# A change to a kernel

A Trainium2 kernel in raw Bass. Each change is traced through the code before it is run; then its result is given, and at the end why.

## The inputs

From the reference program:

~~~python
D_MODEL = 1024
BATCH = 1
SEQ = 512
DEPTH = 2
GRID_W = 64
CTX_LEN = 256
N_MIXERS = 2
NORM_EPS = 1e-6
MLA_HEADS = 8
QK_NOPE = 128
QK_ROPE = 64
V_DIM = 128
Q_LORA = 256
KV_LORA = 128
MLA_WIDTH = MLA_HEADS * V_DIM
MLA_IN_WIDTH = Q_LORA + KV_LORA + QK_ROPE + MLA_WIDTH
ROPE_AXIS_DIM = QK_ROPE // 2
ROPE_THETA = 10000.0
Q_BLOCK = 128
FOURIER_WIDTH = D_MODEL
FOURIER_GROUPS = 8
FOURIER_GROUP_DIM = FOURIER_WIDTH // FOURIER_GROUPS
N_MLA_LAYERS = (DEPTH + 1) // 2
N_FOURIER_LAYERS = DEPTH // 2
ADA_STD = 0.5 * D_MODEL ** -0.5
DEPTH_2 = 1
MOBA_HEADS = 8
MOBA_HEAD_DIM = 64
MOBA_BLOCK = 256
MOBA_TOPK = 3
MOBA_Q_CHUNK = 32
GLA_HEADS = 4
GLA_DK = D_MODEL // 2 // GLA_HEADS
GLA_DV = D_MODEL // GLA_HEADS
GLA_GATE_RANK = 16
GLA_GATE_TAU = 16.0
GLA_CHUNK = 64
T5_BUCKETS = 32
T5_MAX_DIST = 128
D_FF = 4 * D_MODEL
EPS = 1e-6
MOBA_WIDTH = MOBA_HEADS * MOBA_HEAD_DIM
GLA_K_WIDTH = GLA_HEADS * GLA_DK
GLA_V_WIDTH = GLA_HEADS * GLA_DV
D_IN = sum(IN_SPLIT_SIZES)
def setup_inputs(seed=0):
    out = dict(first_inputs(seed))
    for name, value in second_inputs(seed + 1).items():
        if name != "x":
            out[name + "_2"] = value
    return out
def setup_inputs(seed=0):
    import zlib
    import numpy as np
    out = dict(_drawn_inputs(seed))
    spreads = {}
    factors = {'ctx': 7.263,
     'norm_g': 8.0,
     'b_ada': 3.451,
     'mla_g_qa': 8.0,
     'mla_g_kva': 8.0,
     'moba_q_norm_g_2': 8.0,
     'moba_k_norm_g_2': 8.0,
     'gla_gate_bias_2': 4.037,
     'gla_out_norm_g_2': 3.493,
     't5_bias_2': 3.232}
    for name, (base, spread) in spreads.items():
        noise = np.random.default_rng([zlib.crc32(name.encode()), seed]).standard_normal(out[name].shape)
        drawn = base * np.exp(spread * noise) if base else spread * noise
        out[name] = jnp.asarray(drawn.astype(out[name].dtype))
    for name, factor in factors.items():
        out[name] = (out[name] * factor).astype(out[name].dtype)
    return out
~~~

## The kernel

This version passes the check below. Parts that the changes do not touch are left out, as marked.

~~~python
import math
from contextlib import ExitStack
import numpy as np
import concourse.bass as bass
from concourse import mybir
P = 128
T = 512
TC = 256
TK = T + TC
D = 1024
KC = D // P
TT = T // P
# ... lines 13 to 24 left out
MD = 64
# ... lines 26 to 35 left out
A0, G1, HD, MO, FG, FZ, FO, MV, MK, MS, BM, GK, GG, BG, WO, FF = (
# ... lines 37 to 39 left out
ROW = {}
# ... lines 41 to 64 left out
    norm = 1.0 / math.sqrt(T * GROUP)
# ... lines 66 to 82 left out
        self.sem, self.base, self.k = sem, 0, 0
# ... lines 84 to 92 left out
def build(nc, d):
# ... lines 94 to 98 left out
    with ctx:
        KB = 1024
        BASE = 16512
        def at(name, kb, shape, dt=f32):
            return nc.alloc_sbuf_tensor_at(name, shape, dt, offset=BASE + int(kb * KB))
        def sem(name):
            return ctx.enter_context(nc.semaphore(name))
# ... lines 106 to 115 left out
        IDENT = at("ident", 152, [P, P])
# ... lines 117 to 119 left out
        ONES = at("ones", 153, [P, P])
        COLS = at("cols", 153.5, [P, P])
        ADAL = [at(f"ada_lat{n}", 154 + 0.125 * n, [P, 24]) for n in range(2)]
        ADAC = at("ada_ctx", 154.25, [P, 16])
        MULL = [at(f"mul_lat{n}", 154.375 + 0.0625 * n, [P, KC]) for n in range(2)]
        MULC = at("mul_ctx", 154.5, [P, KC])
        CACT = at("c_act", 154.5625, [P, KC, 2])
        ACC2 = at("gained_sq_sum", 204, [P, T])
        RSC = at("row_rstd", 154.6875, [P, 8])
        NMAX = at("neg_max", 154.75, [P, 4])
        PSUM_ = at("prob_sum", 154.8125, [P, 4])
        EPST = at("eps", 154.875, [P, 1])
        QGAIN = at("q_gain", 154.90625, [P, 1])
        DUMMY = at("dummy", 154.9375, [P, 2])
# ... lines 134 to 137 left out
        E = at("stage", 164, [P, 2, T])
        UCH = at("uc_hi", 88, [P, KC, TC], f32r)
# ... lines 140 to 145 stand in the diff
        AQ = [AD[0], AD[1], at("ada_w2", 32, [P, KC, T]), AB[1]]
        AACC = [at("ada_sum0", 156, [P, T]), at("ada_sum1", 158, [P, T]), at("ada_sum2", 204, [P, T])]
        VROWS = at("vec_rows", 168, [NROWS, P])
        JUNK = at("junk", 170, [P, D])
        CTOK = at("ctx_tok", 174, [P, TC // P, D])
# ... lines 151 to 167 left out
        COS, SIN = at("cos", 200, [P, T]), at("sin", 202, [P, T])
# ... lines 169 to 216 left out
        def bank(b, n=T, o=0):
            return PB[:, b * T + o:b * T + o + n]
# ... lines 219 to 227 left out
        hi_done = sem("w_hi_done")
# ... lines 229 to 237 left out
        ones_set = sem("ones_set")
# ... lines 239 to 241 left out
        ada_mm = sem("ada_multiplied")
        s_adaq, ada_used = [s_adaw[0], s_adaw[1], sem("ada_loaded2"), sem("ada_loaded3")], sem("ada_used")
        x_t = sem("x_transposed")
        x_copied = sem("x_copied")
# ... lines 246 to 252 stand in the diff
        bias_row = sem("bias_row_done")
        bias_out = sem("bias_stored")
# ... lines 255 to 266 left out
        norm = {k: sem(f"norm_{k}") for k in ("h", "sq", "acc", "ss", "sqrt", "rstd", "e", "hi", "lo")}
# ... lines 268 to 285 left out
        s_mask = sem("mask_loaded")
# ... lines 287 to 312 left out
            return t0 + j if i is None else per * i + (t0 + j)
        def u_stage(c):
# ... lines 315 to 322 stand in the diff
        TURNED, ROPED, NOPED, K_LAT, K_CTX, O_LAT = 5, 1, 0, 2, 3, 4
        first_units = (ROPED, NOPED, K_LAT, K_CTX)
# ... lines 325 to 328 left out
        def unit_out(j, u):
            if u == TURNED:
                return PB[:, 2 * T:2 * T + TK]
            if u == K_CTX:
                return bank(0 if j else 7, TC)
# ... lines 334 to 350 left out
        def _(sp):
            def ada_weights(q):
                return d["w_ada"][q // 6, :, (q % 6) * T:(q % 6 + 1) * T].rearrange("(k p) n -> p k n", p=P)
            sp.dma_start(IDENT[:], d["identity"]).then_inc(s_const, 16)
            sp.dma_start(XTOK[:], d["x"].rearrange("(m p) n -> p m n", p=P)).then_inc(s_x, 16)
            sp.dma_start(AQ[0][:], ada_weights(0)).then_inc(s_adaq[0], 16)
# ... lines 357 to 359 left out
            for q in range(1, 4):
                sp.dma_start(AQ[q][:], ada_weights(q)).then_inc(s_adaq[q], 16)
            def load_tile(t0, i, j, src, k, per=4):
                if t0 or j >= 2:
                    sp.wait_ge(lo_done, tile_no(t0 - 1, i, j, per))
                sp.dma_start(RAW[:, j % 2, :].rearrange("p (k n) -> p k n", k=k), src.rearrange("(k p) n -> p k n", p=P))\
                    .then_inc(raw_full[j % 2], 16)
# ... lines 367 to 372 left out
            def load(t0, n, w, c0):
                if n == 1:
                    for j in range(4):
                        load_tile(t0, None, j, w[:, c0 + j * P:c0 + (j + 1) * P], KC)
                else:
                    with sp.Fori(0, n) as i:
                        for j in range(4):
                            load_tile(t0, i, j, w[:, bass.ds(4 * P * i + (c0 + j * P), P)], KC)
            def gate_tile(r):
                c0 = QL + KVL + ROPE + r * P
                load_tile(G1 + r - r % 4, None, r % 4, d["mla_w_in"][:, c0:c0 + P], KC)
# ... lines 384 to 391 stand in the diff
            load_tile(A0, None, 2, d["mla_w_in"][:, 2 * P:3 * P], KC)
            sp.wait_ge(ada_mm, 1)
            gate_load(0)
            key_rope_tile()
            sp.wait_ge(row_ss, TT + 1)
            sp.wait_ge(x_t, KC)
            gate_load(1)
            gate_tile(0)
            gate_tile(1)
# ... lines 401 to 403 left out
            gate_tile(2)
            gate_tile(3)
            sp.wait_ge(tile_done, 4)
            gate_load(2)
# ... lines 408 to 420 stand in the diff
                cols = RAW[:, slot, 0:512].rearrange("p (k n) -> p k n", k=2)
                up = d["mla_w_qup"][:, 192 * h:192 * (h + 1)].rearrange("(k p) n -> p k n", p=P)
# ... lines 423 to 425 left out
                    sp.dma_start(cols[:, :, NOPE + ROPE:256], pair).then_inc(kv_raw[slot], 16)
                sp.dma_start(cols[:, :, 0:192], up).then_inc(raw_full[slot], 16)
            for h in range(HEADS):
# ... lines 429 to 439 stand in the diff
            w = d["w_in_2"]
# ... lines 441 to 444 left out
            for t0, c0 in ((MV, 2 * mw), (MK, mw)):
                for j in range(4):
                    load_tile(t0, None, j, w[2 * P * j:2 * P * (j + 1), c0:c0 + T], 2)
# ... lines 448 to 454 left out
            sp.dma_start(CMASK[:], d["chunk_causal"]).then_inc(s_mask, 16)
            low = 3 * mw + 2 * kw + vw
            sp.dma_start(LWR[:], w[:, low:low + P].rearrange("(k p) n -> p k n", p=P)).then_inc(s_mask, 16)
            sp.dma_start(GUP[:], d["gla_gate_up_2"]).then_inc(s_mask, 16)
# ... lines 459 to 479 left out
            for m in range(2 * TT):
                sp.wait_ge(out_c, m + 1)
                half = slice((m // TT) * T, (m // TT + 1) * T)
                sp.dma_start(d["out"][(m % TT) * P:(m % TT + 1) * P, half], OUT[:, m % TT, half]).then_inc(out_s, 16)
            sp.wait_ge(out_s, 16 * 2 * TT)
        @block.gpsimd
        def _(pool):
            def split_lo(t0, i, j, per=4):
                pool.wait_ge(hi_done, tile_no(t0 + 1, i, j, per))
                pool.tensor_tensor(WL[:, j, :], RAW[:, j % 2, :], f(WH[:, j, :]), ALU.subtract).then_inc(lo_done, 1)
            def clear_sum(n):
                pool.memset(ACC[:, 0:T // 2], 0.0).then_inc(norm["acc"], 1)
                pool.memset(ACC[:, T // 2:T], 0.0).then_inc(norm["acc"], 1)
                pool.wait_ge(norm["acc"], so_far(n, "acc") + 2)
            def add_square(n, c, slot):
                pool.wait_ge(norm["sq"], so_far(n, "sq") + c + 1)
                pool.wait_ge(norm["acc"], so_far(n, "acc") + c + 2)
                pool.tensor_tensor(ACC[:], ACC[:], SQ[:, slot, :], ALU.add).then_inc(norm["acc"], 1)
# ... lines 498 to 504 left out
            def head_lo(h):
                pool.wait_ge(hi_done, HD + h + 1)
# ... lines 507 to 512 left out
            def add_half_square(n, cols):
                pool.wait_ge(norm["sq"], n + 1)
                pool.wait_ge(norm["acc"], n + 2)
                pool.tensor_tensor(ACC[:, cols], ACC[:, cols], SQ[:, n % 2, cols], ALU.add).then_inc(norm["acc"], 1)
            for j in range(4):
                add_square(0, j, j % 2)
                pool.wait_ge(norm["h"], j + 1)
                split_lo(MO + 4, None, j)
# ... lines 521 to 529 left out
            with pool.Fori(0, 2) as i:
# ... lines 531 to 537 stand in the diff
                for j in range(4):
# ... lines 539 to 541 left out
                    pool.tensor_tensor(ACC2[:], ACC2[:], E[:, j % 2, :], ALU.add).then_inc(s2_acc, 1)
# ... lines 543 to 579 left out
        def _(act):
            def split_hi(t0, i, j, per=4):
                act.wait_ge(raw_full[j % 2], raw_count(t0, i, j, per))
                act.activation(WH[:, j, :], RAW[:, j % 2, :], ACT.Copy).then_inc(hi_done, 1)
            for name, rows in VECS:
                src = d[name]
                if name in ("q_norm", "k_norm"):
                    for n in range(2):
# ... lines 588 to 593 stand in the diff
            for c in range(4):
                x_copy(c)
            act.wait_ge(cols_done, 1)
            for n in range(2):
                act.activation(CACT[:, :, n], COLS[:, 8 * n:8 * n + 8], ACT.Silu).then_inc(cact_done, 1)
# ... lines 599 to 601 left out
            for m in range(TT):
                if m >= 1:
                    act.wait_ge(row_ss, m)
                act.activation(JUNK[:], XTOK[:, m, :], ACT.Square, accum_out=RSC[:, m:m + 1]).then_inc(row_ss, 1)
# ... lines 606 to 611 stand in the diff
                act.wait_ge(u0_e, c + 1)
# ... lines 613 to 618 stand in the diff
                act.activation(JUNK[:], CTOK[:, m, :], ACT.Square, accum_out=RSC[:, TT + m:TT + m + 1]).then_inc(row_ss, 1)
            act.wait_ge(row_ss, 7)
# ... lines 621 to 626 stand in the diff
            for c in range(KC):
                act.wait_ge(u0_e, KC + c + 1)
                act.activation(UCH[:, c, :], E[:, c % 2, 0:TC], ACT.Copy).then_inc(u0_hi, 1)
            for j in range(4):
# ... lines 631 to 634 left out
                elif j == 2:
                    act.wait_ge(a_ss, 2)
                    act.activation(CK[:, 0:TC], bank(4, TC), ACT.Copy)
                    act.activation(SQ[:, 1, 0:TC], bank(4, TC), ACT.Square).then_inc(a_sq, 1)
                    act.activation(SQ[:, 0, :], bank(2), ACT.Square).then_inc(a_sq, 1)
                    act.activation(CK[:, TC:TK], bank(2), ACT.Copy).then_inc(a_raw, 1)
                else:
                    act.activation(KP[:, 0:TC], bank(5, TC), ACT.Copy).then_inc(a_raw, 1)
                split_hi(G1, None, j)
                if j == 2:
                    act.activation(RQ[:], bank(6), ACT.Sqrt, scale=1.0 / QL, bias=EPST[:]).then_inc(a_sqrt, 1)
            act.wait_ge(a_ss, 4)
            act.activation(RKV[:, 0:TC], bank(4, TC, TC), ACT.Sqrt, scale=1.0 / KVL, bias=EPST[:])
            act.activation(RKV[:, TC:TK], bank(6), ACT.Sqrt, scale=1.0 / KVL, bias=EPST[:]).then_inc(a_sqrt, 1)
            def head_hi(h):
                act.wait_ge(kv_raw[h % 2], 16 * (h // 2 + 2) if h % 2 else 32 * (h // 2 + 1))
                act.wait_ge(raw_full[h % 2], raw_count(HD, None, h))
                act.activation(WH[:, h % 4, 0:768], RAW[:, h % 2, 0:768], ACT.Copy).then_inc(hi_done, 1)
            act.wait_ge(ada_used, 2)
# ... lines 654 to 869 left out
            def query_hi(p):
                act.activation(QH[p][:], bank(q_bank(p)), ACT.Copy, scale=QGAIN[:]).then_inc(q_hi, 1)
            def query_roots(p):
                act.wait_ge(q_ss, p // 2 + 1)
                act.activation(QR[:, p:p + 2, :, :], bank(q_sum_bank(p), 16).rearrange("p (a k n) -> p a k n", a=2, n=2), ACT.Sqrt,
                               scale=1.0 / MD, bias=EPST[:]).then_inc(q_rt, 1)
# ... lines 876 to 882 left out
            for p in range(4):
                act.wait_ge(k_t, p + 1)
                act.activation(KH[:, p, :], bank(p), ACT.Copy, scale=COLS[:, K_GAIN]).then_inc(q_hi, 1)
# ... lines 886 to 924 left out
            next_tile_hi(15)
# ... lines 926 to 932 stand in the diff
                split_hi(GK, None, j)
# ... lines 934 to 937 left out
            for h in range(GH):
                act.wait_ge(l_min, h + 1)
                act.activation(BT[:, h, :], bank(h), ACT.Abs, bias=COLS[:, gb + h:gb + h + 1]).then_inc(l_abs, 1)
            act.wait_ge(l_abs, GH)
            act.activation(BT[:], BT[:], ACT.Exp, scale=-1.0).then_inc(l_abs, 1)
            act.wait_ge(l_abs, GH + 1)
            act.activation(BT[:], BT[:], ACT.Ln, bias=1.0).then_inc(l_ln, 1)
            with act.Fori(0, 2) as i:
# ... lines 946 to 949 left out
                def decays(hh):
                    n = 2 * i + hh
                    act.activation(EB[:], BT[:, n, :], ACT.Exp, scale=1.0 / TAU).then_inc(g_ex, 1)
                    act.activation(EN[:], BT[:, n, :], ACT.Exp, scale=-1.0 / TAU).then_inc(g_ex, 1)
                    act.activation(DEC[:, hh, :].unsqueeze(2), BT[:, n, :].rearrange("p (n c) -> p n c", c=CH)[:, :, CH - 1:CH],
                                   ACT.Exp, scale=1.0 / TAU).then_inc(g_ex, 1)
                def operands(hh):
# ... lines 957 to 964 left out
                    act.activation(SQ[:, 0, :], SQ[:, 0, :], ACT.Exp, scale=1.0 / TAU).then_inc(kd_x, 1)
# ... lines 966 to 982 left out
                def root_silu(hh):
# ... lines 984 to 987 left out
                    act.activation(E[:, 0, :], bank(4 if hh else 1), ACT.Sqrt, scale=1.0 / DV, bias=EPST[:]).then_inc(go_rt, 1)
                    act.activation(SG[:, bass.ds(4 * i + 2 * hh, 2), :], SG[:, bass.ds(4 * i + 2 * hh, 2), :], ACT.Silu).then_inc(g_si, 1)
# ... lines 990 to 1064 left out
        def _(v):
            steps = Steps(link_s)
            def link(ins):
                ins.then_inc(link_s, 1)
                steps.k += 1
                v.wait_ge(link_s, steps.now())
            v.memset(ONES[:], 1.0).then_inc(ones_set, 1)
            v.memset(EPST[:], EPS).then_inc(ones_set, 1)
            v.memset(RSC[:], 0.0).then_inc(ones_set, 1)
            link(v.memset(SEL[:], 1.0))
            link(v.memset(SEL[:, 0, 1:2], 0.0))
            v.memset(SEL[:, 1, 0:1], 0.0).then_inc(ones_set, 1)
            v.wait_ge(cols_t, 1)
            v.tensor_copy(COLS[:, 0:NROWS], bank(7, NROWS)).then_inc(cols_done, 1)
# ... lines 1079 to 1082 left out
            def weigh_quarter(n):
                acc, w = AACC[n][:], AQ[1]
                link(v.tensor_scalar(acc, w[:, 0, :], CACT[:, 0, n:n + 1], None, ALU.mult))
                for k in range(1, KC):
                    ins = v.scalar_tensor_tensor(acc, w[:, k, :], CACT[:, k, n:n + 1], acc, ALU.mult, ALU.add)
# ... lines 1088 to 1090 left out
            v.wait_ge(s_adaq[1], 16)
            v.wait_ge(cact_done, 2)
            weigh_quarter(0)
            v.wait_ge(row_ss, TT + 1)
            link(v.reciprocal(RSC[:, 0:TT], RSC[:, 0:TT]))
            v.wait_ge(s_const, 16)
            for m in range(TT):
                v.tensor_scalar(DIAG[:, m, :], IDENT[:], RSC[:, m:m + 1], None, ALU.mult).then_inc(diag_done, 1)
            weigh_quarter(1).then_inc(ada_used, 1)
            v.wait_ge(bias_mm, 1)
            v.tensor_tensor(BROW[:], PB[:, 0:TOEP], MROW[:], ALU.add).then_inc(bias_row, 1)
            b0, g0 = ROW["b_ada"], ROW["norm_g"]
# ... lines 1103 to 1109 stand in the diff
                scales, weights = slice(KC + 4 * half, KC + 4 * half + 4), COLS[:, g0 + 4 * half:g0 + 4 * half + 4]
                v.scalar_tensor_tensor(MULL[0][:, chunks], ADAL[0][:, scales], 1.0, weights, ALU.add, ALU.mult)
                v.scalar_tensor_tensor(MULC[:, chunks], ADAC[:, scales], 1.0, weights, ALU.add, ALU.mult).then_inc(mod_done, 1)
                v.wait_ge(mod_done, half + 1)
            def lat_e(c):
                if c >= 3:
                    v.wait_ge(u0_lo, c - 2)
                v.scalar_tensor_tensor(u_stage(c), HT[:, c, :], MULL[0][:, c:c + 1], bank(3), ALU.mult, ALU.mult).then_inc(u0_e, 1)
            def lat_lo(c):
# ... lines 1119 to 1125 stand in the diff
                first_modulation(half)
                lat_e(4 * half)
                lat_e(4 * half + 1)
                for c in range(4 * half, 4 * half + 4):
                    if c < 4 * half + 2:
# ... lines 1131 to 1139 stand in the diff
                    v.wait_ge(u0_lo, KC + c - 1)
                v.tensor_scalar(E[:, c % 2, 0:TC], turned_ctx(c), MULC[:, c:c + 1], ADAC[:, c:c + 1], ALU.mult, ALU.add).then_inc(u0_e, 1)
# ... lines 1142 to 1152 stand in the diff
                link(v.stream_shuffle(tmp, src, swap))
                link(v.tensor_tensor(tmp, tmp, SIN[:], ALU.mult))
                return v.tensor_tensor(out, out, tmp, ALU.add)
            link(v.tensor_scalar(QGAIN[:], COLS[:, ROW["q_norm"]:ROW["q_norm"] + 1], MD ** -0.5, None, ALU.mult))
# ... lines 1157 to 1176 stand in the diff
            v.wait_ge(a_sqrt, 1)
            link(v.reciprocal(RQ[:], RQ[:]))
            v.scalar_tensor_tensor(CQ[:, 0, :], CQ[:, 0, :], COLS[:, gq:gq + 1], RQ[:], ALU.mult, ALU.mult)
            v.scalar_tensor_tensor(CQ[:, 1, :], CQ[:, 1, :], COLS[:, gq + 1:gq + 2], RQ[:], ALU.mult, ALU.mult).then_inc(a_n, 1)
            modulation(2)
            v.wait_ge(a_sqrt, 2)
# ... lines 1183 to 1194 stand in the diff
                if u == TURNED:
                    v.tensor_tensor(CTL[:], out.rearrange("p (k n) -> p k n", n=P), f(CTH[:]), ALU.subtract).then_inc(un_lo, 1)
# ... lines 1197 to 1201 left out
                elif u == K_LAT:
                    v.tensor_tensor(KNL[par][:, TC:TK], out, f(KNH[par][:, TC:TK]), ALU.subtract).then_inc(un_lo, 1)
                elif u == K_CTX:
                    v.tensor_tensor(KNL[par][:, 0:TC], out, f(KNH[par][:, 0:TC]), ALU.subtract).then_inc(un_lo, 1)
                else:
                    v.tensor_tensor(OLL[:], out, f(OLH[:]), ALU.subtract).then_inc(un_lo, 1)
            def scale(j, q):
# ... lines 1209 to 1227 left out
            def output(j):
                v.wait_ge(tile_done, HD + j + 1)
                v.tensor_tensor(E[:, 1, :], out_bank(j), SG[:, j, :], ALU.mult).then_inc(o_e, 1)
            def output_lo(j):
                v.wait_ge(o_hi, j + 1)
                v.tensor_tensor(UL[:, j, :], E[:, 1, :], f(UH[:, j, :]), ALU.subtract).then_inc(o_lo, 1)
# ... lines 1234 to 1244 stand in the diff
            scale(0, 0)
            unit(0, TURNED)
            scale(0, 1)
# ... lines 1248 to 1283 left out
            def rstd(n):
                v.wait_ge(norm["sqrt"], so_far(n, "sqrt") + 1)
                v.reciprocal(RS[:], RS[:]).then_inc(norm["rstd"], 1)
                v.wait_ge(norm["rstd"], so_far(n, "rstd") + 1)
            def attention_added(c, out, cols):
                v.scalar_tensor_tensor(HT[:, c, cols], out, ADAL[0][:, 16 + c:17 + c], HT[:, c, cols], ALU.mult, ALU.add).then_inc(norm["h"], 1)
            def half_rstd(h):
                v.wait_ge(norm["sqrt"], h + 1)
                v.reciprocal(norm_rstd(h), RS[:, HALVES[h]]).then_inc(norm["rstd"], 1)
                v.wait_ge(norm["rstd"], h + 1)
            def half_e(h, c):
                if c >= 3 - h:
                    v.wait_ge(norm["lo"], KC * h + c - 2 + h)
                v.scalar_tensor_tensor(norm_stage(h, c), HT[:, c, HALVES[h]], MULL[1][:, c:c + 1], norm_rstd(h),
                                       ALU.mult, ALU.mult).then_inc(norm["e"], 1)
            def half_lo(h, c):
                n = KC * h + c
                v.wait_ge(norm["hi"], n + 1)
                v.scalar_tensor_tensor(UL[:, c, HALVES[h]], norm_stage(h, c), ADAL[1][:, c:c + 1], f(UH[:, c, HALVES[h]]),
                                       ALU.add, ALU.subtract).then_inc(norm["lo"], 1)
            def second_half(c):
                v.wait_ge(tile_done, MO + c + 1)
                attention_added(c, bank(c, HALF), HALVES[1])
# ... lines 1307 to 1312 stand in the diff
            second_half(4)
            half_rstd(0)
# ... lines 1315 to 1330 left out
            for r in range(6, 8):
                modulation(r)
            v.wait_ge(df_hi, 1)
# ... lines 1334 to 1340 stand in the diff
                    v.wait_ge(z_raw, 4 * i + (j + 1))
                    if j >= 2:
                        v.wait_ge(z_lo, 4 * i + (j - 1))
                    v.tensor_tensor(ZF[:, j % 2, 0:HALF], ZR[:, j % 2, 0:HALF], ZR[:, j % 2, HALF:T], ALU.add)
# ... lines 1345 to 1386 left out
            v.tensor_scalar(EW[:], WM[:], EPS / D, EPS ** 3, ALU.mult, ALU.add).then_inc(s2_mix, 1)
            v.wait_ge(r1_sqrt, 1)
            v.reciprocal(RT[:], RT[:]).then_inc(w_rstd, 1)
# ... lines 1390 to 1392 left out
            v.scalar_tensor_tensor(RS[:], RS[:], EPS, bank(2), ALU.mult, ALU.add).then_inc(s2_mix, 1)
# ... lines 1394 to 1451 left out
            def scale(m, q):
# ... lines 1453 to 1495 left out
            link(v.memset(RST[:], 1.0))
            link(v.memset(RST[:].rearrange("p (n c) -> p n c", c=CH)[:, :, 0:1], 0.0))
            v.memset(AMF[:], 0.0).then_inc(on_done, 1)
            gb = ROW["gate_bias"]
            for h in range(GH):
                v.wait_ge(l_up, h + 1)
                v.tensor_scalar(MN[:, h, :], bank(h), COLS[:, gb + h:gb + h + 1], 0.0, ALU.add, ALU.min).then_inc(l_min, 1)
            v.wait_ge(l_ln, 1)
            v.wait_ge(l_min, GH)
# ... lines 1505 to 1511 stand in the diff
                    n = 2 * i + hh
# ... lines 1513 to 1536 left out
                def states(hh):
# ... lines 1538 to 1540 left out
                    for c in range(1, NCH - 1):
                        link(ins)
                        ins = v.scalar_tensor_tensor(SALL[:, c, :], SALL[:, c - 1, :], DEC[:, hh, c:c + 1], kv_bank(c), ALU.mult, ALU.add)
# ... lines 1544 to 1547 left out
                def normed(hh):
# ... lines 1549 to 1553 left out
                    for x in range(2):
                        v.scalar_tensor_tensor(tmp[x], bank(2 + x), COLS[:, og + x:og + x + 1], E[:, 0, :], ALU.mult, ALU.mult).then_inc(on_done, 1)
# ... lines 1556 to 1602 left out
            def quarter(i):
# ... lines 1604 to 1610 left out
                for b in range(8):
                    v.wait_ge(tile_done, tile_no(t0 + 8 + (b // 4) * 4 + 1, i, b % 4, 16))
                    link(v.tensor_tensor(FTMP[:, b % 2, :], bank(b % 4), RS[:], ALU.mult))
                    v.tensor_tensor(HT[:, b, :], FTMP[:, b % 2, :], HT[:, b, :], ALU.add).then_inc(f_h, 1)
# ... lines 1615 to 1622 left out
        def _(pe):
# ... lines 1624 to 1640 left out
            pe.wait_ge(ones_set, 1)
# ... lines 1642 to 1645 left out
            def turn_x(c):
                if c >= 6:
                    pe.wait_ge(x_copied, c - 5)
                for m in range(TT):
                    mm = pe.transpose(bank(c % 6, P, m * P), XTOK[:, m, c * P:(c + 1) * P], IDENT[:])
# ... lines 1651 to 1653 left out
            pe.wait_ge(s_vec, 16 * (len(VECS) + 2))
# ... lines 1655 to 1684 stand in the diff
                if c >= 2:
                    pe.wait_ge(u0_e, KC + c - 1)
                for m in range(TC // P):
                    mm = pe.transpose(turned_ctx(c)[:, m * P:(m + 1) * P], CTOK[:, m, c * P:(c + 1) * P], IDENT[:])
                mm.then_inc(xn_t, 1)
# ... lines 1690 to 1693 left out
            for k in range(KC):
                pe.wait_ge(u0_lo, k + 1)
                for j in range(2):
# ... lines 1697 to 1708 stand in the diff
                    mm = three(bank(2 + j, TC), wsl(WH, j, k), wsl(WL, j, k), UCH[:, k, :], UCL[:, k, :], k == 0, k == KC - 1)
                mm.then_inc(tile_done, 1)
                if j == 2:
                    for n in range(2):
                        pe.wait_ge(a_sq, n + 1)
                        pe.matmul(bank(6), ONES[:], SQ[:, n, :], start=n == 0, stop=n == 1).then_inc(a_ss, 1)
            pe.wait_ge(a_sq, 3)
            pe.matmul(bank(4, TC, TC), ONES[:], SQ[:, 1, 0:TC], start=True, stop=True).then_inc(a_ss, 1)
            def lat_key_sums():
                pe.wait_ge(a_sq, 4)
                pe.wait_ge(a_sqrt, 1)
                pe.matmul(bank(6), ONES[:], SQ[:, 0, :], start=True, stop=True).then_inc(a_ss, 1)
# ... lines 1721 to 1727 stand in the diff
                    pe.wait_ge(a_raw, 4 if r else 2)
                if r == 3:
                    pe.wait_ge(a_n, 1)
# ... lines 1731 to 1737 stand in the diff
                    pe.wait_ge(lo_done, HD + 4)
                    for k in range(TK // P):
                        mm = pe.transpose(unit_out(j, u)[:, k * P:(k + 1) * P], CK[:, k * P:(k + 1) * P], IDENT[:])
                    mm.then_inc(un_mm, 1)
                    return
                pe.wait_ge(lo_done, HD + j + 1)
# ... lines 1744 to 1794 left out
            for u in first_units:
# ... lines 1796 to 1803 stand in the diff
            scores(0, 1)
# ... lines 1805 to 1833 left out
            for j in range(4):
                pe.wait_ge(lo_done, MO + j + 1)
# ... lines 1836 to 1842 left out
            def half_sums(h):
                pe.wait_ge(norm["acc"], 2 + 4 + 4 * (h + 1))
                pe.matmul(bank(3, HALF), ONES[:], ACC[:, HALVES[h]], start=True, stop=True).then_inc(norm["ss"], 1)
            def half_tile(h, j, b, k0=0, k1=KC, ready=False):
                for k in range(k0, k1):
                    if ready:
                        pe.wait_ge(norm["lo"], KC * h + k + 1)
# ... lines 1850 to 1861 stand in the diff
                pe.wait_ge(norm["acc"], so_far(n, "acc") + KC + 2)
                pe.matmul(bank(b), ONES[:], ACC[:], start=True, stop=True).then_inc(norm["ss"], 1)
# ... lines 1864 to 1873 left out
            for j in range(4):
# ... lines 1875 to 1881 stand in the diff
                    pe.wait_ge(z_lo, 4 * i + (j + 1))
# ... lines 1883 to 1928 left out
            pe.wait_ge(norm["acc"], so_far(1, "acc") + KC + 2)
# ... lines 1930 to 1935 left out
            pe.matmul(bank(2), ONES[:], ACC2[:], start=True, stop=True).then_inc(s2_ss, 1)
# ... lines 1937 to 2040 left out
                mm = three(bank(7), LWH[:, k, :], LWL[:, k, :], UH[:, k, :], UL[:, k, :], k == 0, k == KC - 1)
# ... lines 2042 to 2048 stand in the diff
                pe.wait_ge(bm_e, h + 1)
# ... lines 2050 to 2201 left out
~~~

## The check

Each version is built for the chip and then run in the instruction-level simulator with its race detector on. The run must end, and the outputs must be finite and agree with the reference within bounds. A version can fail by a data race, a semaphore race, a deadlock, NaN or inf, wrong values, a read of memory that it has not written, or a refusal by the build. The simulator fills memory that was never written with NaN and refuses most reads of bytes that still belong to an earlier tile.

## Change 1, to the kernel above

~~~diff
--- before.py
+++ after.py
@@ -140,6 +140,8 @@
         UCL = at("uc_lo", 96, [P, KC, TC], f32r)
         DIAG = at("rstd_diag", 160, [P, TT, P])
         SEL = at("two_columns", 155.875, [P, 2, 2])
+        AROW = [at(f"ada_row{n}", 164 - 2 * n, [2, T]) for n in range(2)]
+        AROW.append(at("ada_row2", 166, [2, T]))
         XTOK = at("x_tok", 104, [P, TT, D])
         AD = [at("ada_w0", 120, [P, KC, T]), at("ada_w1", 136, [P, KC, T])]
         AB = [at("ada_back0", 104, [P, KC, T]), at("ada_back1", 88, [P, KC, T])]
@@ -246,7 +248,7 @@
         row_ss = sem("row_sums")
         x_scaled = sem("ctx_scaled")
         diag_done, rs_mm, mod_done = sem("rstd_diag_done"), sem("rstd_spread"), sem("mod0_done")
-        s_rope = sem("rope_loaded")
+        ada_row = sem("ada_rows_copied")
         xn_t = sem("xn_transposed")
         u0_e, u0_hi, u0_lo = sem("u0_e"), sem("u0_hi"), sem("u0_lo")
         bias_mm = sem("bias_mm")
@@ -315,8 +317,13 @@
             return bank(4 + c % 3)
         def turned_ctx(c):
             return bank(6 + c % 2, TC)
-        def ada_part(q):
-            return bank(2 if q % 2 else 7, 8, 8 * (q // 2))
+        ADA0 = 5
+        def ada_row_bank(q):
+            return bank(2 if q == 3 else 6)
+        def ada_columns(q):
+            return bank(7, 8, 8 * q)
+        def ada_sum(r):
+            return AACC[(0, 1, 2, 0, 0, 2, 0, 1)[r]][:]
         def ada_source(r):
             return AD[0] if r == 0 else AB[(r + 1) % 2]
         LAST = HEADS - 1
@@ -384,8 +391,8 @@
             load_tile(A0, None, 0, d["mla_w_in"][:, 0:P], KC)
             load_tile(A0, None, 1, d["mla_w_in"][:, P:2 * P], KC)
             sp.dma_start(CTOK[:], d["ctx"].rearrange("(m p) n -> p m n", p=P)).then_inc(s_ctx, 16)
-            sp.dma_start(COS[:], d["rope_cos"]).then_inc(s_rope, 16)
-            sp.dma_start(SIN[:], d["rope_sin"]).then_inc(s_rope, 16)
+            sp.dma_start(COS[:], d["rope_cos"]).then_inc(s_mask, 16)
+            sp.dma_start(SIN[:], d["rope_sin"]).then_inc(s_mask, 16)
             sp.dma_start(HPICK[:], d["head_pick"]).then_inc(s_mask, 16)
             def gate_load(r):
                 sp.dma_start(ada_source(r)[:], ada_weights(4 + r)).then_inc(s_adaw[r % 2], 16)
@@ -408,13 +415,8 @@
             gate_tile(4)
             sp.wait_ge(ada_used, 3)
             gate_load(3)
-            gate_tile(5)
-            gate_tile(6)
-            sp.wait_ge(ada_used, 4)
-            gate_load(4)
-            sp.wait_ge(ada_used, 5)
-            gate_load(5)
-            gate_tile(7)
+            for r in range(5, 8):
+                gate_tile(r)
             def head_weights(h):
                 sp.wait_ge(lo_done, HD + h - 1)
                 slot = h % 2
@@ -429,11 +431,14 @@
                 head_weights(h)
             load(MO, 2, d["mla_w_out"], 0)
             sp.wait_ge(o_lo, HEADS)
-            for r in range(6, 8):
-                gate_load(r)
+            gate_load(4)
+            gate_load(5)
             sp.dma_start(CDR[:], d["dft_dim"]).then_inc(s_dft, 16)
             for m in range(4):
                 sp.dma_start(DFR[:, 2 * m:2 * m + 2, :], d["dft_tok"][m].rearrange("(k p) n -> p k n", p=P)).then_inc(s_dft, 16)
+            for r in range(6, 8):
+                sp.wait_ge(ada_used, r)
+                gate_load(r)
             load(FG, 2, d["fno_w_in"], D)
             load(FZ, 2, d["fno_w_in"], 0)
             load(FO, 2, d["fno_w_out"], 0)
@@ -531,7 +536,7 @@
                 for j in range(4):
                     split_lo(FZ + 4, i, j)
             pool.wait_ge(norm["rstd"], 2)
-            pool.wait_ge(ada_mm, 12)
+            pool.wait_ge(ada_mm, ADA0 + 8)
             clear_sum(1)
             pool.memset(ACC2[:], 0.0).then_inc(s2_acc, 1)
             with pool.Fori(0, 2) as i:
@@ -588,6 +593,8 @@
                         act.dma_start(VROWS[ROW[name]:ROW[name] + 1, n * MD:(n + 1) * MD], src).then_inc(s_vec, 16)
                 else:
                     act.dma_start(VROWS[ROW[name]:ROW[name] + rows, :], src).then_inc(s_vec, 16)
+            act.wait_ge(ones_set, 2)
+            act.activation(DUMMY[:, 0:1], EPST[:], ACT.Silu)
             def x_copy(c):
                 act.wait_ge(x_t, c + 1)
                 act.activation(HT[:, c, :], bank(c % 6), ACT.Copy).then_inc(x_copied, 1)
@@ -606,6 +613,11 @@
             act.wait_ge(row_ss, TT)
             act.wait_ge(ones_set, 3)
             act.activation(RSC[:, 0:TT], RSC[:, 0:TT], ACT.Sqrt, scale=1.0 / D, bias=EPST[:]).then_inc(row_ss, 1)
+            def ada_row_copy(n, q, done):
+                act.wait_ge(ada_mm, done)
+                act.activation(AROW[n][:], ada_row_bank(q)[0:2, :], ACT.Copy).then_inc(ada_row, 1)
+            ada_row_copy(0, 0, 1)
+            ada_row_copy(1, 2, 2)
             split_hi(A0, None, 0)
             split_hi(A0, None, 1)
             def lat_hi(c):
@@ -613,6 +625,7 @@
                 act.activation(UH[:, c, :], u_stage(c), ACT.Identity, bias=ADAL[0][:, c:c + 1]).then_inc(u0_hi, 1)
             for c in range(4):
                 lat_hi(c)
+            ada_row_copy(2, 3, 4)
             act.wait_ge(s_ctx, 16)
             for m in range(TC // P):
                 act.wait_ge(row_ss, TT + 1 + m)
@@ -621,6 +634,9 @@
             act.activation(RSC[:, TT:6], RSC[:, TT:6], ACT.Sqrt, scale=1.0 / D, bias=EPST[:]).then_inc(row_ss, 1)
             for c in range(4, KC):
                 lat_hi(c)
+            act.wait_ge(row_ss, 9)
+            for m in range(TC // P):
+                act.activation(CTOK[:, m, :], CTOK[:, m, :], ACT.Copy, scale=RSC[:, TT + m:TT + m + 1]).then_inc(x_scaled, 1)
             split_hi(A0, None, 2)
             act.wait_ge(kv_raw[1], 16)
             split_hi(A0, None, 3)
@@ -926,7 +942,7 @@
             act.wait_ge(gm_s, KC)
             for c in range(KC):
                 act.activation(MX[:, c, :], MX[:, c, :], ACT.Sigmoid).then_inc(gm_s, 1)
-            act.wait_ge(s_mask, 64)
+            act.wait_ge(s_mask, 96)
             act.activation(LWH[:], LWR[:], ACT.Copy).then_inc(l_hi, 1)
             for j in range(4):
                 act.wait_ge(tile_done, BM + j + 1)
@@ -1103,7 +1119,7 @@
             def first_modulation(half):
                 chunks = slice(4 * half, 4 * half + 4)
                 two = lambda ap: ap.rearrange("p (g c) -> p g c", c=KC)[:, :, chunks]
-                part = bank(2 if half else 7, 16).rearrange("p (g c n) -> p g c n", g=2, n=2)
+                part = bank(7, 32).rearrange("p (g c n) -> p g c n", g=2, n=2)[:, :, chunks, :]
                 bias = two(COLS[:, b0:b0 + 16])
                 v.tensor_tensor(two(ADAL[0][:, 0:16]), part[:, :, :, 0], bias, ALU.add)
                 link(v.tensor_tensor(two(ADAC[:]), part[:, :, :, 1], bias, ALU.add))
@@ -1119,7 +1135,7 @@
                 v.wait_ge(u0_hi, c + 1)
                 v.scalar_tensor_tensor(UL[:, c, :], u_stage(c), ADAL[0][:, c:c + 1], f(UH[:, c, :]), ALU.add, ALU.subtract).then_inc(u0_lo, 1)
             for half in range(2):
-                v.wait_ge(ada_mm, 4 if half else 2)
+                v.wait_ge(ada_mm, ADA0 if half else 3)
                 if half == 0:
                     v.wait_ge(rs_mm, 1)
                     v.wait_ge(x_copied, KC)
@@ -1131,9 +1147,7 @@
                         lat_e(c + 2)
                     lat_lo(c)
             v.wait_ge(row_ss, 8)
-            link(v.reciprocal(RSC[:, TT:6], RSC[:, TT:6]))
-            for m in range(TC // P):
-                v.tensor_scalar(CTOK[:, m, :], CTOK[:, m, :], RSC[:, TT + m:TT + m + 1], None, ALU.mult).then_inc(x_scaled, 1)
+            v.reciprocal(RSC[:, TT:6], RSC[:, TT:6]).then_inc(row_ss, 1)
             def ctx_e(c):
                 v.wait_ge(xn_t, c + 1)
                 if c >= 2:
@@ -1142,11 +1156,12 @@
             def ctx_lo(c):
                 v.wait_ge(u0_hi, KC + c + 1)
                 v.tensor_tensor(UCL[:, c, :], E[:, c % 2, 0:TC], f(UCH[:, c, :]), ALU.subtract).then_inc(u0_lo, 1)
-            ctx_e(0)
-            for c in range(KC):
-                if c < KC - 1:
-                    ctx_e(c + 1)
-                ctx_lo(c)
+            def ctx_chunks():
+                ctx_e(0)
+                for c in range(KC):
+                    if c < KC - 1:
+                        ctx_e(c + 1)
+                    ctx_lo(c)
             swap = [16 + x for x in range(16)] + list(range(16))
             def rotate(out, src, tmp):
                 v.tensor_tensor(out, src, COS[:], ALU.mult)
@@ -1157,20 +1172,19 @@
             link(v.tensor_scalar(COLS[:, ROW["g_qa"]:ROW["g_qa"] + 2], COLS[:, ROW["g_qa"]:ROW["g_qa"] + 2], MLA_SCALE, None, ALU.mult))
             def modulation(r):
                 v.wait_ge(s_adaw[r % 2], 16 * (1 + r // 2 + 1))
-                if r >= 3:
-                    v.wait_ge(ada_mm, 4 + r - 2)
-                if r == 5:
-                    v.wait_ge(hi_done, HD + 2)
+                if r == 3:
+                    v.wait_ge(ada_mm, ADA0 + 1)
                 v.wait_ge(ada_used, r + 1)
-                acc, w = AACC[r % 3][:], ada_source(r)
-                part = acc if r >= 6 else bank(1 if r == 5 else 7)
+                acc, w = ada_sum(r), ada_source(r)
+                part = acc if r >= 6 else bank(7 if r else 5)
                 link(v.tensor_scalar(part, w[:, 0, :], CACT[:, 0, 0:1], None, ALU.mult))
                 for k in range(1, KC - 1):
                     link(v.scalar_tensor_tensor(part, w[:, k, :], CACT[:, k, 0:1], part, ALU.mult, ALU.add))
                 v.scalar_tensor_tensor(acc, w[:, KC - 1, :], CACT[:, KC - 1, 0:1], part, ALU.mult, ALU.add).then_inc(ada_used, 1)
             modulation(0)
+            ctx_chunks()
             modulation(1)
-            v.wait_ge(s_rope, 32)
+            v.wait_ge(s_mask, 48)
             v.wait_ge(tile_done, 4)
             rotate(KP[:, TC:TK], bank(3), E[:, 0, :]).then_inc(a_n, 1)
             gq, gk = ROW["g_qa"], ROW["g_kva"]
@@ -1183,12 +1197,9 @@
             link(v.reciprocal(RKV[:], RKV[:]))
             v.scalar_tensor_tensor(CK[:], CK[:], COLS[:, gk:gk + 1], RKV[:], ALU.mult, ALU.mult).then_inc(a_n, 1)
             modulation(3)
-            modulation(4)
             for n, (lo, hi, src) in enumerate(((KPL, KPH, KP), (CQL, CQH, CQ), (CKL, CKH, CK))):
                 v.wait_ge(a_hi, n + 1)
                 v.tensor_tensor(lo[:], src[:], f(hi[:]), ALU.subtract).then_inc(a_lo, 1)
-            modulation(5)
-            v.wait_ge(ada_used, 7)
             def unit(j, u):
                 par, out = j % 2, unit_out(j, u)
                 v.wait_ge(un_hi, unit_no(j, u))
@@ -1234,11 +1245,10 @@
             rope(0)
             for u in (ROPED, NOPED, K_LAT):
                 unit(0, u)
-            v.wait_ge(ada_mm, 10)
+            v.wait_ge(ada_mm, ADA0 + 4)
             mod = bank(5, 64).rearrange("p (c n) -> p c n", n=2)
             v.tensor_tensor(ADAL[0][:, 16:24], mod[:, 0:8, 0], COLS[:, b0 + 16:b0 + 24], ALU.add)
-            link(v.tensor_tensor(ADAL[1][:, 0:16], mod[:, 8:24, 0], COLS[:, b0 + 24:b0 + 40], ALU.add))
-            link(v.scalar_tensor_tensor(MULL[1][:], ADAL[1][:, 8:16], 1.0, COLS[:, g0 + 8:g0 + 16], ALU.add, ALU.mult))
+            link(v.tensor_tensor(ADAL[1][:, 0:8], mod[:, 8:16, 0], COLS[:, b0 + 24:b0 + 32], ALU.add))
             unit(0, K_CTX)
             top(0, 0)
             top(0, 1)
@@ -1307,6 +1317,11 @@
             for c in range(4):
                 v.wait_ge(tile_done, MO + c + 1)
                 attention_added(c, bank(c), slice(0, T))
+                if c < 2:
+                    modulation(4 + c)
+            v.wait_ge(ada_mm, ADA0 + 6)
+            link(v.tensor_tensor(ADAL[1][:, 8:16], mod[:, 16:24, 0], COLS[:, b0 + 32:b0 + 40], ALU.add))
+            link(v.scalar_tensor_tensor(MULL[1][:], ADAL[1][:, 8:16], 1.0, COLS[:, g0 + 8:g0 + 16], ALU.add, ALU.mult))
             for c in range(4, KC):
                 v.wait_ge(mo_half, c - 3)
                 attention_added(c, bank(c - 4, HALF), HALVES[0])
@@ -1334,7 +1349,7 @@
             v.tensor_tensor(CDL[:], CDR[:], f(CDH[:]), ALU.subtract).then_inc(df_lo, 1)
             v.wait_ge(df_hi, 2)
             v.tensor_tensor(DFL[:], DFR[:], f(DFH[:]), ALU.subtract).then_inc(df_lo, 1)
-            v.wait_ge(ada_mm, 12)
+            v.wait_ge(ada_mm, ADA0 + 8)
             link(v.tensor_tensor(ADAL[1][:, 16:24], mod[:, 24:32, 0], COLS[:, b0 + 40:b0 + 48], ALU.add))
             with v.Fori(0, 2) as i:
                 def z_in(j):
@@ -1505,7 +1520,7 @@
             link(v.tensor_tensor(MN[:], MN[:], BT[:], ALU.subtract))
             for h in range(GH):
                 v.tensor_tensor_scan(BT[:, h, :], RST[:], MN[:, h, :], 0.0, ALU.mult, ALU.add).then_inc(b_done, 1)
-            v.wait_ge(s_mask, 64)
+            v.wait_ge(s_mask, 96)
             with v.Fori(0, 2) as i:
                 steps.loop(i, 2 * 7)
                 def operands(hh):
@@ -1655,30 +1670,43 @@
             pe.transpose(bank(7, NROWS), VROWS[:], IDENT[0:NROWS, 0:NROWS]).then_inc(cols_t, 1)
             for c in range(5, KC):
                 turn_x(c)
-            def ada(q):
-                pe.wait_ge(s_adaq[q], 16)
+            def ada(q, k0=0, k1=KC):
+                if k0 == 0:
+                    pe.wait_ge(s_adaq[q], 16)
+                for k in range(k0, k1):
+                    mm = pe.matmul(ada_row_bank(q)[0:2, :], CACT[:, k, :], AQ[q][:, k, :], start=k == 0, stop=k == KC - 1)
+                if k1 == KC:
+                    mm.then_inc(ada_mm, 1)
+            def turn_row(n, q):
+                pe.wait_ge(ada_row, n + 1)
                 for b in range(4):
-                    for k in range(KC):
-                        mm = pe.matmul(ada_part(q)[:, 2 * b:2 * b + 2], AQ[q][:, k, b * P:(b + 1) * P], CACT[:, k, :], start=k == 0, stop=k == KC - 1)
-                mm.then_inc(ada_mm, 1)
+                    mm = pe.transpose(ada_columns(q)[:, 2 * b:2 * b + 2], AROW[n][:, b * P:(b + 1) * P], IDENT[0:2, 0:2])
+                return mm
             pe.wait_ge(cact_done, 2)
             ada(0)
             pe.wait_ge(bias_row, 1)
             pe.wait_ge(x_copied, KC)
             pe.matmul(bank(0), T5R[:], HOT[:, 0:T], start=True, stop=True)
             pe.matmul(bank(1, P), T5R[:], HOT[:, T:TOEP], start=True, stop=True).then_inc(bias_mm, 1)
+            turn_row(0, 0)
+            for _ in range(8):
+                pe.matmul(bank(3, P), ONES[:], ONES[:], start=True, stop=True)
             ada(2)
             pe.wait_ge(diag_done, TT)
             for m in range(TT):
                 mm = pe.matmul(bank(3, P, m * P), ONES[:], DIAG[:, m, :], start=True, stop=True)
             mm.then_inc(rs_mm, 1)
-            ada(3)
-            pe.wait_ge(ones_set, 4)
-            pe.wait_ge(ada_used, 1)
-            for b in range(4):
-                for n in range(2):
-                    mm = pe.matmul(ada_part(1)[:, 2 * b:2 * b + 2], AACC[n][:, b * P:(b + 1) * P], SEL[:, n, :], start=n == 0, stop=n == 1)
-            mm.then_inc(ada_mm, 1)
+            ada(3, 0, 1)
+            turn_row(1, 2).then_inc(ada_mm, 1)
+            ada(3, 1, KC)
+            def last_columns():
+                turn_row(2, 3)
+                pe.wait_ge(ones_set, 4)
+                pe.wait_ge(ada_used, 1)
+                for b in range(4):
+                    for n in range(2):
+                        mm = pe.matmul(ada_columns(1)[:, 2 * b:2 * b + 2], AACC[n][:, b * P:(b + 1) * P], SEL[:, n, :], start=n == 0, stop=n == 1)
+                mm.then_inc(ada_mm, 1)
             def turn_ctx(c):
                 if c == 0:
                     pe.wait_ge(x_scaled, 2)
@@ -1697,12 +1725,15 @@
                     mm = lat_step(j, k)
                     if k == KC - 1:
                         mm.then_inc(tile_done, 1)
+                if k == 0:
+                    pe.wait_ge(mod_done, 1)
+                    last_columns()
             for j in range(2, 4):
                 pe.wait_ge(lo_done, j + 1)
                 for k in range(KC):
                     mm = lat_step(j, k)
-                    if k % 2 == 1:
-                        turn_ctx(4 * (j - 2) + k // 2)
+                    if j == 3:
+                        turn_ctx(k)
             for j in range(2, 4):
                 for k in range(KC):
                     pe.wait_ge(u0_lo, KC + k + 1)
@@ -1721,7 +1752,7 @@
             def modulation(r):
                 pe.wait_ge(ada_used, r + 2)
                 for b in range(4):
-                    mm = pe.matmul(bank(5, 2, 2 * (4 * r + b)), AACC[r % 3][:, b * P:(b + 1) * P], ONES[:, 0:2], start=True, stop=True)
+                    mm = pe.matmul(bank(5, 2, 2 * (4 * r + b)), ada_sum(r)[:, b * P:(b + 1) * P], ONES[:, 0:2], start=True, stop=True)
                 mm.then_inc(ada_mm, 1)
             for r in range(7):
                 if r < 2:
@@ -1731,7 +1762,7 @@
                 product(G1 + r, r % 4, UH, UL)
                 if r == 0:
                     lat_key_sums()
-                for x in {1: (0, 1), 4: (2,), 5: (3,), 6: (4,)}.get(r, ()):
+                for x in {1: (0, 1), 3: (2,), 5: (3,)}.get(r, ()):
                     modulation(x)
             def unit(j, u):
                 if u == TURNED:
@@ -1796,8 +1827,6 @@
                 unit(0, u)
             pe.wait_ge(lo_done, G1 + 8)
             for k in range(KC):
-                if k == KC // 2:
-                    modulation(5)
                 mm = three(bank(3), wsl(WH, 3, k), wsl(WL, 3, k), UH[:, k, :], UL[:, k, :], k == 0, k == KC - 1)
             mm.then_inc(tile_done, 1)
             scores(0, 0)
@@ -1850,12 +1879,15 @@
                     mm = three(bank(b, HALF), wsl(WH, j, k), wsl(WL, j, k), UH[:, k, HALVES[h]], UL[:, k, HALVES[h]],
                                k == 0, k == KC - 1)
                 return mm
+            modulation(4)
+            modulation(5)
             for j in range(4):
                 pe.wait_ge(lo_done, MO + 4 + j + 1)
                 half_tile(0, j, j).then_inc(mo_half, 1)
             half_tile(1, 0, 4, 0, 6)
             half_sums(0)
             half_tile(1, 0, 4, 6, KC).then_inc(tile_done, 1)
+            pe.wait_ge(norm["h"], 5)
             for j in range(1, 4):
                 half_tile(1, j, 4 + j).then_inc(tile_done, 1)
             def sums(n, b):
@@ -1875,7 +1907,7 @@
                 product(FG + 4 + j, j, UH, UL)
             for r in range(6, 8):
                 modulation(r)
-            pe.wait_ge(s_mask, 16)
+            pe.wait_ge(s_mask, 48)
             pe.wait_ge(df_lo, 2)
             with pe.Fori(0, 2) as i:
                 def dims(j):
@@ -2042,7 +2074,7 @@
             mm.then_inc(l_mm, 1)
             pe.wait_ge(gm_s, KC)
             branch(2)
-            pe.wait_ge(s_mask, 64)
+            pe.wait_ge(s_mask, 96)
             pe.wait_ge(l_cp, 1)
             branch(3)
             for h in range(GH):
~~~

### Trace

1. Hunks in order.
- `AROW`: [2,T] rows at KB 164, 162 and 166. `E` covers 164 to 168.
- `s_rope` is dropped and `ada_row` added.
- `ada_part` becomes `ada_row_bank` (6, or 2 for q=3), `ada_columns` (bank 7), `ada_sum`, `ADA0 = 5`.
- COS and SIN move to `s_mask`.
- SP moves `gate_load(4)` and `(5)` behind `o_lo`, and 6 and 7 behind `ada_used`.
- Pool waits for `ADA0 + 8`.
- ACT gains a dummy Silu, three row copies and the CTOK scaling; its mask wait becomes 96.
- DVE: new `first_modulation` view, new waits, `ctx_chunks`, modulations 4 and 5 moved into the output projection.
- PE: row-form `ada`, `turn_row`, `last_columns`, `turn_ctx` under j=3, moved `modulation` calls, a wait on `norm["h"]`, mask waits.

2. `ada_mm` is counted along PE. `ada(0)` gives 1, `ada(2)` 2, `turn_row(1, 2)` 3, `ada(3,1,KC)` 4, `last_columns` 5; eight modulations end at 13. `ada(3,0,1)` has k1=1 and adds nothing. The waits 1, 2, 4 (ACT), 3 and 5 (DVE), 9, 11 and 13 agree.

3. New matmul: `CACT[:, k, :]` is [128,2], `AQ[q][:, k, :]` [128,512], output [2,512], one bank. The transpose takes [2,128] with a 2x2 identity to [128,2], the form already used for `VROWS`. The group of `ada(3)` in bank 2 is split by transposes in bank 7. The Trainium skill's PSUM page makes a first matmul clear the written bits only in its own bank, so bank 2 keeps accumulating.

4. Can `ada(2)` overwrite bank 6 before ACT copied row 0? `turn_row(0, 0)` waits `ada_row` 1 ahead of it on PE. Next, `u_stage` is `bank(4 + c % 3)`, so `lat_e(2)` writes bank 6; DVE has waited `ada_mm` 3, and `turn_row(1, 2)` waited `ada_row` 2. Bank 6 is free by then.

5. Bank 7. The `VROWS` columns were read before `cols_done`, and `cact_done` 2 follows that on ACT, which PE awaits. Half 0 reads columns 0-7 and 16-23 (q=0, 2). `last_columns` writes 24-31 and 8-15 only behind `pe.wait_ge(mod_done, 1)`, after the half-0 reads. Half 1 waits for 5. The view (g=2, c=8, n=2) puts quarter q at 8q, matching `ada_columns`.

6. Bank 2 holds row 3 until ACT copies it after `lat_hi(3)`. `lat_step` for j=2 comes after `last_columns`, whose `turn_row(2, 3)` waits `ada_row` 3. Could that wait cycle? ACT needs `u0_e` 4 and `ada_mm` 4. DVE reaches `lat_e(3)` using `u0_lo` 1, with nothing from PE past 3, and PE has already issued 4. No cycle.

7. `AROW` bytes. `AROW[0]` and `AROW[2]` lie in `E`. Their readers precede `ada_mm` 3 and 5, and `ctx_e` first writes `E` after 5. `AROW[1]` starts at 162, where `DIAG` ends (160 + 2 KB). Any unprinted tile at 162 cannot be judged. Each row is written by ACT before its transpose.

8. The eight dummy matmuls write `bank(3, P)` after `x_copied` KC; the DIAG matmuls overwrite the same columns with start=True before `rs_mm`. Harmless. The dummy Silu reads EPST, covered by `ones_set` 2.

9. CTOK scaling: `row_ss` runs 4, 5, 7, 8, then DVE's reciprocal gives 9. ACT waits 9 after `lat_hi(7)`, while DVE reaches the reciprocal after `lat_lo(7)`, which needs only that `lat_hi(7)`. PE waits `x_scaled` 2 before `turn_ctx(0)`.

10. `turn_ctx(k)` in j=3: k=0 writes bank 6, whose last user `lat_lo(5)` is behind `u0_lo` 8; k=1 writes bank 7 after half 1's reads; k=2 waits `u0_e` 9, k=7 waits 14. DVE runs `modulation(0)` first, needing `gate_load(0)` (semaphore 32), issued after `ada_mm` 1. Its partial sum is in bank 5, freed by `lat_lo(7)`, and context tile j=3 enters bank 5 only after `u0_lo` 9, later on DVE. ACT reaches the context copies past `split_hi(A0, 3)`, which needs no context transpose. The chain moves.

11. `AACC` reuse. `modulation(0)` overwrites sum 0 after 5, so `last_columns` has read it. r=3 reuses sum 0 behind `ADA0 + 1`. r=4 reuses sum 0 and r=5 sum 2 after DVE waited `ADA0 + 4`. r=6 follows `ADA0 + 6`. r=7 uses sum 1, read by PE for r=1 long before. The removed `hi_done` and `ada_used` 7 waits went with bank 1 and the early r=5, both gone.

12. Weight buffers. r=4 goes to `AB[1]` and r=5 to `AB[0]` behind `o_lo` HEADS, where the old code loaded 6 and 7 into the same buffers. r=6 waits `ada_used` 6 (modulation 4 done), r=7 waits 7. Does SP block what modulation 4 needs? All MO tiles are loaded earlier, and modulation 4 needs only `tile_done` MO+1 and its load. FG loads wait, yet no printed line on that path needs them.

13. Bank 5 in the output projection. PE modulations 4 and 5 write columns 32-47; `half_tile(1, 1, 5)` would destroy them. Is the DVE read first? `mod[:, 16:24, 0]` is read under `link` before `attention_added(4)`, the fifth `norm["h"]`, and PE waits `norm["h"]` 5 before bank 5. That increment needs `mo_half` 1, issued earlier on PE. Bank 7 is used by DVE modulations 4 and 5 and by `half_tile(1, 3, 7)`, after PE waited `ada_used` 7.

14. `s_mask`: COS, SIN and HPICK make 48; CMASK, LWR and GUP make 96. The later three are issued on SP after loads that depend on work behind DVE's wait for 48, so they cannot fill that count early. Waits of 48 and 96 each need the full total.

15. Columns: r=2,3 give 8:16 into `ADAL[1][:, 0:8]` with bias +24; r=4,5 give 16:24 into 8:16 with bias +32. `MULL[1]` is formed before `half_rstd(0)`, hence before `half_e`. Values agree.

16. No printed line fails. The riskiest access is the bank 5 overwrite, closed by `pe.wait_ge(norm["h"], 5)`; what remains is unprinted tiles at 156 to 164 and 204. The forecast is a pass.

Verdict before the run: it passes the check (chance of passing: 82 in 100).

### Result

The version deadlocked.

~~~text
DeadlockException: Deadlock detected!
simulate(): machine quiescent with 40 timeline(s) still parked — deadlock:
  core 0 I-1002: parked on SemWait { wait: SyncWait { sync_type: semaphore, id: 163, ant_name: Some("norm_sq"), wait_mode: sem_ge_imm, wait_value: Some(2), wait_reg: None }, receive_overhead_ns: 8 }
  core 0 I-11309: parked on SemWait { wait: SyncWait { sync_type: semaphore, id: 103, ant_name: Some("w_lo_done"), wait_mode: sem_ge_reg, wait_value: None, wait_reg: Some("SP_tmp_315") }, receive_overhead_ns: 0 }
  core 0 I-1975: parked on SemWait { wait: SyncWait { sync_type: semaphore, id: 162, ant_name: Some("norm_h"), wait_mode: sem_ge_imm, wait_value: Some(2), wait_reg: None }, receive_overhead_ns: 4 }
  core 0 I-4025: parked on SemWait { wait: SyncWait { sync_type: semaphore, id: 111, ant_name: Some("ada_loaded0"), wait_mode: sem_ge_imm, wait_value: Some(64), wait_reg: None }, receive_overhead_ns: 11 }
  core 0 I-7287: parked on SemWait { wait: SyncWait { sync_type: semaphore, id: 120, ant_name: Some("ada_used"), wait_mode: sem_ge_imm, wait_value: Some(6), wait_reg: None }, receive_overhead_ns: 29 }
[cut]
~~~

## Trying a fix

DVE (I-4025) waits for `ada_loaded0` 64, modulation 4's load. SP (I-11309) waits for `w_lo_done` in a loop: likely the last of `load(MO, 2, ...)`, which stands before `gate_load(4)`. Tile MO+7 needs `lo_done` MO+6, so Pool must split MO+5. Pool (I-1002) first needs `norm_sq` 2; that square likely waits at I-1975 for `norm_h` 2. DVE gives it in `attention_added(1)`, behind `modulation(4)`: a cycle. PE (I-7287) waits for `ada_used` 6, modulation 4's own count. The `if c < 2` lines set it off; step 12 overlooked that the last MO loads need them. Both modulations must follow all four additions, whose tiles PE finishes before its own modulation 4. Moving the gate loads earlier instead would touch buffers guarded by `o_lo`.

~~~diff
--- before.py
+++ after.py
@@ -1318,6 +1318,6 @@
                 v.wait_ge(tile_done, MO + c + 1)
                 attention_added(c, bank(c), slice(0, T))
-                if c < 2:
-                    modulation(4 + c)
+            for r in range(4, 6):
+                modulation(r)
             v.wait_ge(ada_mm, ADA0 + 6)
             link(v.tensor_tensor(ADAL[1][:, 8:16], mod[:, 16:24, 0], COLS[:, b0 + 32:b0 + 40], ALU.add))
~~~

The four additions give `norm_h` 4 without a gate load, so Pool can split through MO+7, SP can finish the MO loads and issue both gate loads, and DVE and PE can count `ada_used` 6 and 7. No count changes, and `ADA0 + 6` still guards `MULL[1]` and bank 5. The order of left-out ACT lines and the bytes of the sums at 156 and 204 remain uncertain, as does any fault later than the deadlock. A pass is likely. Chance of passing: 83 in 100.

The patched version passed the check.

The run confirms that the cycle is gone; no chip ran it. The patch cures it but gives up the interleaving of modulations with additions. "must follow all four additions" is false: the printed Pool waits need two. The gate loads could also stand behind `sp.wait_ge(o_lo, HEADS)` and ahead of the last MO loads, so "instead would touch" is no objection. PE only waits on `ada_used`. The reading of I-1975 guesses at left-out lines, but the printed `pool.wait_ge(norm["h"], j + 1)` with j=1 closes the same cycle without it.

## Why change 1 failed

Each engine runs its stream in order behind its waits, by the code and the message; a load issued behind others inherits all their waits. Before the change `gate_load(4)` stood ahead of the output weights, and the first `attention_added` loop held no modulation. A chip, not run, would hang too: the Trainium skill's page "Debugging Trainium Hangs" lists unsatisfiable semaphore waits.

The trace in hindsight. Step 12 went wrong at "All MO tiles are loaded earlier". It assumed that the eight output tiles load without waiting for the output projection's own results. Setting j=1 in Pool's printed `split_lo(MO + 4, None, j)` loop against the wait of the last tile's load would have shown DVE waiting for its own later increment.

Step 12's comparison with the old loads 6 and 7 also misled: those stood behind the same load, but nothing inside the first `attention_added` loop waited for them. Step 13's order on bank 5 holds, but the run parks at PE's `modulation(4)` before it. Step 16's "No printed line fails" is false for the reason given for step 12, and the bank 5 overwrite was not the riskiest point. Step 2's counts, including 13 for `ada_mm`, hold on recount. The patched version keeps SP's order and moves the consumer.

To carry over. When a load moves behind others on an issuing queue, or its consumer moves, list every wait inside the loads ahead of it, run the last tile's count, and check whether that count needs, directly or through other engines, an increment that the consumer's engine gives only after its wait for the load.
